# A change to a kernel

A Trainium2 kernel in Tile. Each change is traced through the code before it is run; then its result is given, and at the end why.

## The inputs

From the reference program:

~~~python
D_MODEL = 1024
BATCH = 1
SEQ = 512
DEPTH = 1
MEM_LEN = 256
A_HEADS = 8
A_HEAD_DIM = 64
A_WIDTH = A_HEADS * A_HEAD_DIM
MOBA_BLOCK = 256
MOBA_TOPK = 3
Q_BLOCK = 128
G_HEADS = 4
G_WIDTH = D_MODEL - A_WIDTH
G_HEAD_V = G_WIDTH // G_HEADS
G_KEY_WIDTH = G_WIDTH // 2
G_HEAD_K = G_KEY_WIDTH // G_HEADS
G_GATE_RANK = 16
G_GATE_NORM = 16.0
G_CHUNK = 64
MIX_WIDTH = A_WIDTH + G_WIDTH
IN_SPLITS = (A_WIDTH, A_WIDTH, A_WIDTH, G_KEY_WIDTH, G_KEY_WIDTH, G_WIDTH, G_GATE_RANK, G_WIDTH)
IN_COLS = 3 * A_WIDTH + 2 * G_KEY_WIDTH + G_WIDTH + G_GATE_RANK + G_WIDTH
X_HEADS = 4
X_HEAD_DIM = D_MODEL // X_HEADS
D_FF = 4 * D_MODEL
RP_BUCKETS = 32
RP_MAX_DIST = 128
EPS = 1e-6
GMLP_WIDTH = 512
GMLP_GROUPS = 4
GMLP_GROUP_DIM = GMLP_WIDTH // GMLP_GROUPS
CHUNK = 128
ATTN_PATTERNS = ((128, 1), (512, 4), (2048, 16))
N_ATTN_GROUPS = len(ATTN_PATTERNS)
HEADS_PER_GROUP = 4
HEAD_DIM = 128
ATTN_GROUP_WIDTH = HEADS_PER_GROUP * HEAD_DIM
ROPE_DIM = HEAD_DIM // 4
def setup_inputs(seed=0):
    out = dict(first_inputs(seed))
    for name, value in second_inputs(seed + 1).items():
        if name != "x":
            out[name + "_2"] = value
    return out
def setup_inputs(seed=0):
    import zlib
    import numpy as np
    out = dict(_drawn_inputs(seed))
    spreads = {}
    factors = {'norm_xattn': 8.0,
     'norm_mem': 6.001,
     'b_gate_2': 8.0,
     'ln_v_bias_2': 5.854,
     'norm_mlp': 3.855}
    for name, (base, spread) in spreads.items():
        noise = np.random.default_rng([zlib.crc32(name.encode()), seed]).standard_normal(out[name].shape)
        drawn = base * np.exp(spread * noise) if base else spread * noise
        out[name] = __import__('jax').numpy.asarray(drawn.astype(out[name].dtype))
    for name, factor in factors.items():
        out[name] = (out[name] * factor).astype(out[name].dtype)
    return out
~~~

## The kernel

This version passes the check below. Parts that the changes do not touch are left out, as marked.

~~~python
import math
from contextlib import ExitStack
import numpy as np
import concourse.bass as bass
import concourse.tile as tile
from concourse import mybir
F32 = mybir.dt.float32
F32R = mybir.dt.float32r
BF16 = mybir.dt.bfloat16
U8 = mybir.dt.uint8
I32 = mybir.dt.int32
AF = mybir.ActivationFunctionType
ALU = mybir.AluOpType
AX = mybir.AxisListType
PSUM = bass.MemoryType.PSUM
DRAM = bass.MemoryType.DRAM
P = 128
T = 512
D = 1024
KT = 8
NC = 4
EPS = 1e-6
BIG = 1e30
N_U8 = 10
N_ST = 3
N_K4 = 8
N_K2 = 19
AHEAD = 1
LATE = 100
WARM = 12
LEVELS = (64, 32, 16, 8, 4, 2, 1)
def f32(ap):
    return ap.bitcast(F32)
class Event:
    def __init__(self):
        self.time = None
class Tokens:
    def __init__(self, n):
        self.n = n
class Threads:
    def __init__(self):
        self.t = 0.0
        self.list = []
        self.n = 0
    def spawn(self, gen, prio):
        self.n += 1
        self.list.append([prio, self.n, gen, self.t])
        self.list.sort(key=lambda x: x[:2])
    def fire(self, ev, lat=0.0):
        ev.time = self.t + lat
    def ready(self, w):
        if isinstance(w, Event):
            return math.inf if w.time is None else w.time
        if isinstance(w, Tokens):
            return 0.0 if w.n > 0 else math.inf
        if isinstance(w, (list, tuple)):
            if any(isinstance(x, Tokens) and x.n < w.count(x) for x in w):
                return math.inf
            return max(self.ready(x) for x in w)
        return w
# ... lines 61 to 80 left out
class Kernel:
    def __init__(self, tc, ctx, ins, out, dbg=None):
        self.tc, self.nc, self.I, self.out, self.dbg = tc, tc.nc, ins, out, dbg
        self.cp = ctx.enter_context(tc.tile_pool(name="cp", bufs=1))
        self.sb = ctx.enter_context(tc.tile_pool(name="sb", bufs=1))
        self.pp = ctx.enter_context(tc.tile_pool(name="pp", bufs=1, space=PSUM))
        self.dp = ctx.enter_context(tc.tile_pool(name="dp", bufs=1, space=DRAM))
        self.n = 0
        self.th = Threads()
        self.order = list(self.weight_order())
        self.loaded = []
    def name(self, s):
        self.n += 1
        return f"{s}_{self.n}"
    def u8(self, shape, dt=F32, name="u8"):
        return self.sb.tile(shape, dt, tag="u8", bufs=N_U8, name=self.name(name))
    def k4(self, shape, dt=F32, name="k4"):
        return self.sb.tile(shape, dt, tag="k4", bufs=N_K4, name=self.name(name))
    def k2(self, shape, dt=F32, name="k2"):
        return self.sb.tile(shape, dt, tag="k2", bufs=N_K2, name=self.name(name))
    def sm(self, shape, name="sm"):
        return self.sb.tile(shape, F32, tag="sm", bufs=40, name=self.name(name))
    def gain(self, src, width=D):
        g = (self.k4 if width > 512 else self.k2)([P, width], F32, "gain")
        self.nc.sync.dma_start(g, self.I[src].partition_broadcast(P))
        return g
    def psum(self, tag, n, shape):
        return self.pp.tile(list(shape), F32, tag=tag, bufs=n, name=self.name(tag))
    def acc(self, shape=(P, 512)):
        return self.psum("acc", 4, shape)
    def tr(self, shape=(P, 512)):
        return self.psum("tr", 2, shape)
    def aux(self, shape=(P, 512)):
        return self.psum("aux", 2, shape)
    def dump(self, name, ap):
        if self.dbg is not None and name in self.dbg:
            self.nc.sync.dma_start(self.dbg[name], f32(ap) if ap.dtype == F32R else ap)
# ... lines 118 to 139 left out
    def mlp_order(self, s):
        def up(e):
            return [(f"w_up{s}", 2 * e + i, KT, 256) for i in range(2)]
        yield from up(0)
        for e in range(8):
            if e < 7:
                yield from up(e + 1)
            yield f"w_down{s}", e, 4, 512
            yield f"w_down{s}", 8 + e, 4, 512
    def weight_ahead(self, n):
        while self.order and len(self.loaded) < n:
            o = self.order.pop(0)
            self.loaded.append((o[:2], self.load(*o)))
    def load(self, key, idx, nk, w, after=None):
# ... lines 154 to 158 left out
        for a in range(0, nk, step):
            s = slice(a, min(a + step, nk))
            st = self.sb.tile([P, s.stop - a, w], F32, tag="st", bufs=N_ST, name=self.name("st"))
# ... lines 162 to 168 left out
    def weight(self, key, idx):
        self.weight_ahead(1 + AHEAD)
        got, w = self.loaded.pop(0)
        assert got == (key, idx), (got, key, idx)
        return w
    def mm(self, ps, lhsT, rhs, start, stop):
        n = math.prod(rhs.shape[1:])
        m = math.prod(lhsT.shape[1:])
        if rhs.dtype == F32R:
            self.th.t += max(n, 256) / 2400 + 0.003
        else:
            self.th.t += max(n * 4 / 2400, 2 * m / 1200) + 0.003
        self.nc.tensor.matmul(ps, lhsT, rhs, start=start, stop=stop)
    def mm3(self, ps, lh, ll, rh, rl, start, stop):
        self.mm(ps, lh, rh, start, False)
        self.mm(ps, lh, rl, False, False)
        self.mm(ps, ll, rh, False, stop)
    def transpose(self, ps, src):
        self.th.t += 0.11
        self.nc.tensor.transpose(ps, src, self.ident)
    def split(self, src, hi, lo):
        self.nc.scalar.activation(hi, src, AF.Copy)
        self.nc.vector.tensor_sub(lo, src, f32(hi))
    def rstd(self, ss, width, n, eps=EPS):
        nc = self.nc
        v = self.sm([P, width], "var")
        nc.gpsimd.tensor_scalar(v, ss, 1.0 / n, eps, op0=ALU.mult, op1=ALU.add)
        r = self.sm([P, width], "rstd")
        nc.gpsimd.tensor_tensor(r, v, self.mhalf[:, :width], op=ALU.pow)
        return r
    def norm(self, src, gain, out):
        nc = self.nc
        ss = self.sm([P, 1], "ss")
        nc.scalar.activation(self.junk, src, AF.Square, accum_out=ss)
        r = self.rstd(ss, 1, D)
        nc.vector.scalar_tensor_tensor(out, src, r, gain, op0=ALU.mult, op1=ALU.mult)
    def to_T(self, src, nk, hi, lo):
        for k0 in range(0, nk, 4):
            ps = (self.aux if k0 else self.tr)([P, 4, P])
            for k in range(4):
                self.transpose(ps[:, k, :], src(k0 + k))
            self.split(ps, hi[:, k0 : k0 + 4, :], lo[:, k0 : k0 + 4, :])
    def norm_T(self, src, gain, hi, lo, ev, lat=3.5):
        xn = self.k4([P, D], F32, "xn")
        self.norm(src, gain, xn)
        yield lat
        self.to_T(lambda k: xn[:, self.cs(k)], KT, hi, lo)
        self.th.fire(ev, 1.7)
    def cs(self, c):
        return slice(c * P, (c + 1) * P)
    def tm(self, ps, lhs, w, k0=0, first=True, last=True):
        n = sum(hi.shape[1] for hi, _ in w)
        k = 0
        for hi, lo in w:
            for j in range(hi.shape[1]):
                self.mm3(ps, *lhs(k0 + k), hi[:, j, :], lo[:, j, :], first and k == 0, last and k == n - 1)
                k += 1
    def a_chunk(self, c):
        return lambda k: (self.ah[:, k, self.cs(c)], self.al[:, k, self.cs(c)])
    def fm(self, ps, unit, m, rhs, n=KT):
        hi, lo = unit
        for k in range(n):
            self.mm3(ps, hi[:, k, self.cs(m)], lo[:, k, self.cs(m)], *rhs(k), k == 0, k == n - 1)
    def a_all(self, s=slice(0, T)):
        return lambda k: (self.ah[:, k, s], self.al[:, k, s])
    def fm_halves(self, units, h):
        ps = [self.acc() for _ in range(2 * len(units))]
        for hf in range(2):
            yield [h[2 * hf], h[2 * hf + 1]]
            s = slice(256 * hf, 256 * hf + 256)
            for i, p in enumerate(ps):
                self.fm(p[:, s], units[i // 2], i % 2, self.a_all(s))
                yield
        return ps
    def consts(self):
        nc, I, cp = self.nc, self.I, self.cp
        self.ident = cp.tile([P, P], F32, name="ident")
        self.mhalf = cp.tile([P, 16], F32, name="mhalf")
        nc.gpsimd.memset(self.mhalf, -0.5)
        self.ones = cp.tile([P, P], F32, name="ones")
        nc.gpsimd.memset(self.ones, 1.0)
        self.junk = cp.tile([P, D], BF16, name="junk")
# ... lines 251 to 254 left out
        self.ah = cp.tile([P, KT, T], F32R, name="ah")
        self.al = cp.tile([P, KT, T], F32R, name="al")
        self.x = [None] * NC
    def run(self):
        self.consts()
        self.th.spawn(self.main(), 9)
        self.th.run()
        assert not self.order and not self.loaded
    def main(self):
        yield from self.block1_mix()
        yield from self.block1_rest()
        yield from self.block2_mix()
        yield from self.block2_rest()
    def block1_mix(self):
        nc, I, th = self.nc, self.I, self.th
# ... lines 270 to 273 left out
        def x_piece(j):
            st = self.k4([P, 2, T], F32, "xT")
            nc.sync.dma_start(st, I["x_T"][j].rearrange("p (a t) -> p a t", a=2))
            for i in range(2):
                k = 2 * j + i
                nc.scalar.activation(self.ah[:, k, :], st[:, i, :], AF.Copy, scale=gm[:, k : k + 1])
                nc.vector.scalar_tensor_tensor(self.al[:, k, :], st[:, i, :], gm[:, k : k + 1], f32(self.ah[:, k, :]),
                                               op0=ALU.mult, op1=ALU.subtract)
                th.fire(ex[k])
        def after(i):
            if i < 2:
                x_piece(i + 1)
                if i == 1:
                    x_piece(3)
# ... lines 288 to 307 left out
        for c in range(NC):
            nc.scalar.activation(glr[:, c, :], ps[c][:, :16], AF.Copy, scale=rs[:, c : c + 1])
            nc.scalar.activation(va[:, c, 0:248], ps[c][:, 16:264], AF.Copy, scale=rs[:, c : c + 1])
        w = self.weight("w_in_a", 1)
        for c in range(NC):
            ps = (self.aux if c < 2 else self.tr)()
            self.tm(ps[:, :264], self.a_chunk(c), [w])
            nc.scalar.activation(va[:, c, 248:512], ps[:, :264], AF.Copy, scale=rs[:, c : c + 1])
        self.spread(rsb, rs, NC)
        self.rs, self.rsb = rs, rsb
# ... lines 318 to 343 left out
        def mix_T(c):
            yield eo + eg + [win]
            self.to_T(src(c), KT, self.ah[:, :, self.cs(c)], self.al[:, :, self.cs(c)])
            th.fire(mix[c], 1.7)
# ... lines 348 to 351 left out
    def spread(self, out, rs, n):
        nc = self.nc
        ps = self.aux()
        for c in range(n):
            d = self.k2([P, P], F32, "dg")
            nc.vector.tensor_scalar(d, self.ident, rs[:, c : c + 1], None, op0=ALU.mult)
            self.mm(ps[:, self.cs(c)], self.ones, d, True, True)
        nc.scalar.activation(out, ps[:, : n * P], AF.Copy)
# ... lines 360 to 372 left out
    def tm256(self, u, func, out):
        w = self.weight("w_in_u", u)
        for c2 in range(2):
            ps = self.acc([P, 2, 256])
            for cc in range(2):
                self.tm(ps[:, cc, :], self.a_chunk(2 * c2 + cc), [w])
                yield
            for cc in range(2):
                c = 2 * c2 + cc
                self.nc.scalar.activation(out[:, c, :], ps[:, cc, :], func, scale=self.rs[:, c : c + 1])
    def rel_bias(self):
        nc, I = self.nc, self.I
# ... lines 385 to 395 left out
        gd = self.dp.tile([8, 640], F32, name="gd")
        nc.sync.dma_start(gd, mk)
        self.rd = self.dp.tile([8, P * 639], F32, name="rd")
        nc.sync.dma_start(self.rd.rearrange("h (p l) -> h p l", l=639), gd[:, None, :639].to_broadcast([8, P, 639]))
    def moba(self, pr, q, k, ev, va, oa, done):
# ... lines 401 to 407 left out
        for hh in range(2):
# ... lines 409 to 419 left out
        def item(c, hh):
# ... lines 421 to 428 left out
            nc.vector.tensor_tensor_reduce(
                out=p[:, :n], in0=s[:, :n], in1=bias[:, hh, 384 - P * c : 512], scale=1.0, scalar=3.0e38,
                op0=ALU.add, op1=ALU.min, accum_out=mn)
            nc.scalar.activation(p[:, :n], p[:, :n], AF.Exp, bias=mn, scale=-1.0, accum_out=l8[:, c, hh : hh + 1])
            yield 0.3 + n * 1.1e-3
            self.t_aux.n += 1
# ... lines 435 to 456 left out
                                    r8[:, :, :, None].to_broadcast([P, NC, 2, 64]), op=ALU.mult)
            th.fire(done, 1.5)
        for c in range(NC):
            for hh in range(2):
                th.spawn(item(c, hh), 3)
    def gla_consts(self, glr):
        nc, I = self.nc, self.I
        self.wg = self.sb.tile([16, 256], F32, tag="wgate", name="wgate")
        nc.sync.dma_start(self.wg, I["w_gate_up"])
        self.bg = self.sm([P, 2], "bgate")
        nc.sync.dma_start(self.bg, I["b_gate"])
        self.ones2 = self.sm([P, 2], "ones2")
        nc.sync.dma_start(self.ones2, I["c_ones2"])
        self.rst = self.k2([P, T], F32, "rst")
        nc.sync.dma_start(self.rst, I["c_reset"])
        self.gm = self.sb.tile([P, 5, P], U8, tag="gmask", name="gmask")
        gm = self.k4([P, 5, P], I32, "gmask32")
        nc.sync.dma_start(gm, I["c_gmask"])
        nc.vector.tensor_copy(self.gm, gm)
        self.gn = self.sb.tile([P, P], F32, tag="gn", name="gn")
        nc.sync.dma_start(self.gn, I["g_norm"].partition_broadcast(P))
        self.gT = self.k2([16, T], F32, "glrT")
        self.e_gT = Event()
        def tr():
            yield 2.0
            yield self.t_tr
            gps = self.tr()
            for c in range(NC):
                self.transpose(gps[:16, self.cs(c)], glr[:, c, :])
            nc.vector.tensor_copy(self.gT, gps[:16, :])
            yield 0.8
            self.t_tr.n += 1
            self.th.fire(self.e_gT)
        self.th.spawn(tr(), 2)
    def gla(self, pr, q, k, ev, vr, evr, og, done):
        nc = self.nc
        at = self.k4([P, 2, T], F32, "AT")
        nc.gpsimd.memset(at, 0.0)
        yield [self.e_gT, self.t_aux]
        b = self.k2([P, T], F32, "bcum")
        e = self.k2([P, T], F32, "lse")
        ps = self.aux()
        self.mm(ps, self.wg[:, self.cs(pr)], self.gT, True, True)
        nc.vector.tensor_scalar(b, ps, self.bg[:, pr : pr + 1], 0.0, op0=ALU.add, op1=ALU.min)
        nc.scalar.activation(e, ps, AF.Abs, bias=self.bg[:, pr : pr + 1])
        nc.scalar.activation(e, e, AF.Exp, scale=-1.0)
        nc.scalar.activation(e, e, AF.Ln, bias=1.0)
        nc.vector.tensor_sub(e, b, e)
        nc.vector.tensor_tensor_scan(b, self.rst, e, 0.0, op0=ALU.mult, op1=ALU.add)
        yield 1.5
        self.t_aux.n += 1
        def prep(s):
            n = T // (2 * s)
            v = lambda a: a.rearrange("p (n two s) -> p n two s", two=2, s=s)
            xt = self.k2([P, T], F32, "glev")
            cb = v(b)[:, :, 0, s - 1 : s].to_broadcast([P, n, s])
            nc.vector.tensor_sub(v(xt)[:, :, 0, :], cb, v(b)[:, :, 0, :])
            nc.vector.tensor_sub(v(xt)[:, :, 1, :], v(b)[:, :, 1, :], cb)
            nc.scalar.activation(xt, xt, AF.Exp, scale=1.0 / 16)
            nc.gpsimd.tensor_mul(v(xt)[:, :, 0, :], v(xt)[:, :, 0, :], v(k)[:, :, 0, :])
            nc.vector.tensor_mul(v(xt)[:, :, 1, :], v(xt)[:, :, 1, :], v(q)[:, :, 1, :])
            return xt
        yield ev
        xts = [prep(LEVELS[0]), prep(LEVELS[1])]
        yield 8.0
        for hh in range(2):
            yield self.t_aux
            o = slice(64 * hh, 64 * hh + 64)
            ps = self.aux([P, NC, P])
            blocks = ((xts[0], 0, 64), (xts[1], 0, 32), (xts[1], 64, 32))
            for c in range(NC):
                for xt, j, s in blocks:
                    self.mm(ps[j : j + s, c, j + s : j + 2 * s], xt[o, c * P + j : c * P + j + s],
                            xt[o, c * P + j + s : c * P + j + 2 * s], True, True)
            a = at[:, hh, :].rearrange("p (c i) -> p c i", i=P)
            for xt, j, s in blocks:
                nc.vector.tensor_copy(a[j : j + s, :, j + s : j + 2 * s], ps[j : j + s, :, j + s : j + 2 * s])
            xts.append(prep(LEVELS[2 + hh]))
            yield 1.5
            self.t_aux.n += 1
        for li in range(2, len(LEVELS)):
            xt = xts[li]
            for hh in range(2):
                yield self.t_aux
                o = slice(64 * hh, 64 * hh + 64)
                ps = self.aux([P, NC, P])
                for c in range(NC):
                    self.mm(ps[:, c, :], xt[o, self.cs(c)], xt[o, self.cs(c)], True, True)
                nc.vector.copy_predicated(at[:, hh, :].rearrange("p (c i) -> p c i", i=P),
                                          self.gm[:, li - 2 : li - 1, :].to_broadcast([P, NC, P]), ps)
                if hh == 0 and li + 2 < len(LEVELS):
                    xts.append(prep(LEVELS[li + 2]))
                yield 1.5
                self.t_aux.n += 1
        x = self.k2([P, T], F32, "qkd")
        nc.gpsimd.tensor_mul(x, q, k)
        b3 = b.rearrange("p (n t) -> p n t", t=P)
        kd = self.k2([P, T], F32, "kd")
        nc.vector.tensor_sub(kd.rearrange("p (n t) -> p n t", t=P), b3[:, :, P - 1 : P].to_broadcast([P, NC, P]), b3)
        nc.scalar.activation(kd, kd, AF.Exp, scale=1.0 / 16)
        nc.gpsimd.tensor_mul(kd, kd, k)
        qe = b
        nc.scalar.activation(qe, b, AF.Exp, scale=1.0 / 16)
        eb = self.sm([P, NC], "eb")
        nc.vector.tensor_copy(eb, qe.rearrange("p (c t) -> p c t", t=P)[:, :, P - 1])
        nc.gpsimd.tensor_mul(qe, qe, q)
        yield 4.0
        yield self.t_tr
        dps = self.tr()
        for c in range(NC):
            self.mm(dps[:, 2 * c : 2 * c + 2], x[:, self.cs(c)], self.ones2, True, True)
        dg = self.sm([P, NC, 2], "diag")
        nc.vector.tensor_copy(dg.rearrange("p c h -> p (c h)"), dps[:, :8])
        yield 0.5
        self.t_tr.n += 1
        kdT = []
        for c in range(NC - 1):
            yield self.t_tr
            kt = self.tr()
            self.transpose(kt[:, :P], kd[:, self.cs(c)])
            kdT.append(self.k2([P, P], F32, "kdT"))
            nc.vector.tensor_copy(kdT[c], kt[:, :P])
            yield 0.5
            self.t_tr.n += 1
        yield evr
        vg, rg = vr
        sq = self.sm([P, NC, 2], "gss")
        S = None
        for c in range(NC):
            if c < NC - 1:
                yield self.t_aux
                us = self.aux()
                self.mm(us[:, :256], kdT[c], vg[:, c, :], True, True)
                sn = self.sb.tile([P, P], F32, tag="S", bufs=4, name=self.name("S"))
                for hh in range(2):
                    o = slice(64 * hh, 64 * hh + 64)
                    if c == 0:
                        nc.vector.tensor_copy(sn[o, :], us[o, self.cs(hh)])
                    else:
                        nc.vector.scalar_tensor_tensor(sn[o, :], S[o, :], eb[o, c : c + 1], us[o, self.cs(hh)],
                                                       op0=ALU.mult, op1=ALU.add)
                yield 1.0
                self.t_aux.n += 1
            yield self.t_aux
            ps = self.aux([P, 2, P])
            for hh in range(2):
                o = slice(64 * hh, 64 * hh + 64)
                if c > 0:
                    self.mm(ps[:, hh, :], qe[o, self.cs(c)], Sp[o, :], True, False)
                self.mm(ps[:, hh, :], at[:, hh, self.cs(c)], vg[:, c, self.cs(hh)], c == 0, True)
                nc.vector.scalar_tensor_tensor(og[:, c, hh, :], vg[:, c, self.cs(hh)], dg[:, c, hh : hh + 1], ps[:, hh, :],
                                               op0=ALU.mult, op1=ALU.add)
                nc.scalar.activation(self.junk[:, :P], og[:, c, hh, :], AF.Square, accum_out=sq[:, c, hh : hh + 1])
            if c < NC - 1:
                S = Sp = sn
            yield 1.0
            self.t_aux.n += 1
        r = self.rstd(sq.rearrange("p c h -> p (c h)"), 8, P)
        of, rf = og.rearrange("p c h d -> p (c h) d"), rg.rearrange("p c (h d) -> p (c h) d", d=P)
        nc.gpsimd.tensor_tensor(rf, rf, self.gn[:, None, :].to_broadcast([P, 8, P]), op=ALU.mult)
        nc.gpsimd.tensor_tensor(rf, rf, r[:, :, None].to_broadcast([P, 8, P]), op=ALU.mult)
        nc.gpsimd.tensor_mul(of, of, rf)
        self.th.fire(done, 9.0)
    def mem_norm(self):
        nc, I, th = self.nc, self.I, self.th
        g = self.gain("norm_mem")
        mh = self.u8([P, KT, 256], F32R, "mh")
        ml = self.u8([P, KT, 256], F32R, "ml")
        em = [Event(), Event()]
        for c in range(2):
            mt = self.k4([P, D], F32, "mem")
            nc.sync.dma_start(mt, I["mem"][self.cs(c), :])
            th.spawn(self.norm_T(mt, g, mh[:, :, self.cs(c)], ml[:, :, self.cs(c)], em[c], 6.0), 4)
        self.mT = mh, ml
        return em
    def mem_kv(self, em):
        mh, ml = self.mT
        yield em
        self.kv = []
        for h in range(4):
            t = self.u8([P, 4, 2, 256], F32R, "kv")
            w = self.weight("w_xk", h)
            ps = self.acc([P, 2, 256])
            for m in range(2):
                self.fm(ps[:, m, :], w, m, lambda k: (mh[:, k, :], ml[:, k, :]))
                yield
            self.split(ps, t[:, 0], t[:, 1])
            w = self.weight("w_xv", h)
            ps = self.acc([P, 2, 256])
            for c in range(2):
                self.tm(ps[:, c, :], lambda k: (mh[:, k, self.cs(c)], ml[:, k, self.cs(c)]), [w])
                yield
            self.split(ps, t[:, 2], t[:, 3])
            self.kv.append(t)
    def block1_rest(self):
        nc, I, th = self.nc, self.I, self.th
        h2 = [Event() for _ in range(NC)]
        g = None
        for b in range(2):
            w = [self.weight("w_out", 2 * b + i) for i in range(2)]
            if b == 0:
                for c in range(NC):
                    self.x[c] = self.k4([P, D], F32, "x")
                    nc.sync.dma_start(self.x[c], I["x"][self.cs(c), :])
            else:
                g = self.gain("norm_xattn")
            for c in range(NC):
                if b == 0:
                    yield self.mix[c]
                ps = self.acc()
                self.tm(ps, self.a_chunk(c), w)
                self.add_x(c, b, ps)
                if b == 1:
                    th.spawn(self.norm_T(self.x[c], g, self.ah[:, :, self.cs(c)], self.al[:, :, self.cs(c)], h2[c]), 1)
                yield
        self.dump("x1", self.x[3])
        o, eo = [], []
        for h in range(4):
            if h == 0:
                w = [self.weight("w_xq", i) for i in range(2)]
                ps = yield from self.fm_halves(w, h2)
            elif h > 1:
                w.append(self.weight("w_xq", h))
            q = []
            for m in range(2):
                if h > 1:
                    ps.append(self.acc())
                    self.fm(ps[2 * h + m], w[h], m, self.a_all())
                p = ps[2 * h + m]
                qt = [self.k2([P, T], F32R, "qx") for _ in range(2)]
                nc.scalar.activation(qt[0], p, AF.Copy, scale=-1.0 / 16)
                nc.vector.scalar_tensor_tensor(qt[1], p, -1.0 / 16, f32(qt[0]), op0=ALU.mult, op1=ALU.subtract)
                q.append(qt)
                yield
            ev, eq = Event(), Event()
            th.fire(eq, 1.3)
            o.append([])
            eo.append(ev)
            th.spawn(self.xattn(q, self.kv[h], eq, o[h], ev), 2)
        h3 = [Event() for _ in range(NC)]
        lhs = lambda c: lambda k: (o[k // 2][0][:, k % 2, self.cs(c)], o[k // 2][0][:, 2 + k % 2, self.cs(c)])
        for kh in range(2):
            w = [None, None]
            order = [(c, b) for b in range(2) for c in range(NC)] if kh == 0 else [(c, b) for c in range(NC) for b in range(2)]
            for c, b in order:
                if w[b] is None:
                    w[b] = self.weight("w_xo", 2 * b + kh)
                yield eo[2 * kh : 2 * kh + 2]
                ps = self.acc()
                self.tm(ps, lhs(c), w[b : b + 1], 4 * kh)
                self.add_x(c, b, ps)
                if kh == 1 and (c, b) == (0, 0):
                    g = self.gain("norm_mlp")
                if kh == 1 and b == 1:
                    th.spawn(self.norm_T(self.x[c], g, self.ah[:, :, self.cs(c)], self.al[:, :, self.cs(c)], h3[c]), 1)
                yield
        self.dump("x2", self.x[3])
        gs = []
        self.xd = self.dp.tile([T, D], F32, name="xd")
        self.h4 = [Event() for _ in range(NC)]
        def done(c, b):
            if (c, b) == (0, 0):
                gs.extend((self.gain("norm_final"), self.gain("norm_mix_pre_2")))
            if b == 1:
                th.spawn(self.norm2(c, *gs, self.h4[c]), 1)
        yield from self.mlp("", h3, lambda e, c, b, ps: self.add_x(c, b, ps), done)
    def norm2(self, c, g1, g2, ev):
        nc, x = self.nc, self.x[c]
        v = self.k4([P, D], F32, "v2")
        xn = v
        ss = self.sm([P, 2], "ss")
        nc.scalar.activation(self.junk, x, AF.Square, accum_out=ss[:, 0:1])
        nc.vector.tensor_mul(v, x, g1)
        nc.scalar.activation(self.junk, v, AF.Square, scale=1.0 / 32, accum_out=ss[:, 1:2])
        r1 = self.rstd(ss[:, 0:1], 1, D)
        r2 = self.sm([P, 1], "r2")
        nc.gpsimd.tensor_mul(r2, ss[:, 1:2], r1)
        nc.gpsimd.tensor_scalar(r2, r2, r1, EPS, op0=ALU.mult, op1=ALU.add)
        nc.gpsimd.tensor_tensor(r2, r2, self.mhalf[:, :1], op=ALU.pow)
        nc.gpsimd.tensor_mul(r2, r2, r1)
        nc.scalar.activation(x, v, AF.Copy, scale=r1)
        nc.sync.dma_start(self.xd[self.cs(c), :], x)
        if c == 3:
            self.dump("b1", x)
        nc.vector.scalar_tensor_tensor(xn, v, r2, g2, op0=ALU.mult, op1=ALU.mult)
        yield 6.0
        self.to_T(lambda k: xn[:, self.cs(k)], KT, self.ah[:, :, self.cs(c)], self.al[:, :, self.cs(c)])
        self.th.fire(ev, 1.7)
    def add_x(self, c, b, ps):
        s = slice(512 * b, 512 * b + 512)
        self.nc.vector.tensor_add(self.x[c][:, s], self.x[c][:, s], ps)
    def xattn(self, q, kv, ev, out, done):
        nc = self.nc
        p = self.k4([P, NC, 256], F32, "px")
        l4 = self.sm([P, 4], "l4")
        yield [ev, self.t_aux, self.t_aux]
        for cp in range(2):
            s = self.aux([P, 2, 256])
            mn = self.sm([P, 2], "mn2")
            for cc in range(2):
                for m in range(2):
# ... lines 758 to 760 left out
            for cc in range(2):
                c = 2 * cp + cc
                nc.scalar.activation(p[:, c, :], s[:, cc, :], AF.Exp, bias=mn[:, cc : cc + 1], scale=-1.0, accum_out=l4[:, c : c + 1])
            r = self.sm([P, 2], "r2")
            s2 = slice(2 * cp, 2 * cp + 2)
            nc.vector.reciprocal(r, l4[:, s2])
# ... lines 767 to 796 left out
        def evac(e, ps):
            r = self.k2([P, T], F32, "relu")
            nc.scalar.activation(r, ps, AF.Relu)
            nc.gpsimd.tensor_mul(r, r, r)
            t = [self.k2([P, T], F32R, "hid") for _ in range(2)]
            self.split(r, *t)
            hid.setdefault(e, []).append(t)
        def up(e):
            w = [self.weight(f"w_up{sfx}", 2 * e + i) for i in range(2)]
            if e == 0:
                for ps in (yield from self.fm_halves(w, h)):
                    evac(e, ps)
                return
            for m in range(4):
                ps = self.acc()
                self.fm(ps, w[m // 2], m % 2, self.a_all())
                evac(e, ps)
                yield
# ... lines 815 to 830 left out
    def block2_mix(self):
        nc, I, th = self.nc, self.I, self.th
        rope = self.k4([32, 2, T], F32, "rope")
        nc.sync.dma_start(rope, I["c_rope"].rearrange("p (a t) -> p a t", a=2))
        ma = self.k4([P, 3, 256], F32, "maskA")
        nc.sync.dma_start(ma, I["c_maska"].rearrange("p (a t) -> p a t", a=3))
        mb = self.sb.tile([P, 256], F32, tag="maskB", name="maskB")
        nc.sync.dma_start(mb, I["c_maskb"])
        i4 = self.sb.tile([P, 36], F32, tag="i4", name="i4")
        nc.sync.dma_start(i4, I["c_i4"])
        yb, ey = None, []
        for i in range(4):
# ... lines 843 to 847 left out
            ey.append(Event())
            th.spawn(self.dilated(i, ev, *qk, v0, v12, ma, mb, i4, *yb, ey[i]), 2)
        ya, ea = yield from self.gmlp()
        bg = self.sm([P, 16], "bg2")
# ... lines 852 to 868 left out
            for n, y in enumerate((ya, yb)):
                ps = self.acc()
                self.fm(ps, w[n], m % 4, lambda k: (y[0][:, k, :], y[1][:, k, :]), 4)
                t = gt[8 * n + m]
                nc.vector.tensor_mul(t, t, ps)
                yield
            nc.gpsimd.tensor_add(t, t, gt[m])
            self.split(t, self.ah[:, m, :], self.al[:, m, :])
        self.dump("mgh", self.ah)
        yield 0.0
    def heads_qk(self, i, rope):
        nc, I = self.nc, self.I
        tiles = []
        C, S = rope[:, 0, :], rope[:, 1, :]
        same = lambda a: a
        first = i == 0
        if first:
            w = [self.weight("w_in_2f", 2 + u) for u in range(2)]
            pss = yield from self.fm_halves(w, self.h4)
        for m in range(6):
            if first and m < 4:
                ps = pss[m]
            else:
                if m % 2 == 0:
                    w = self.weight("w_in_2f", 2 + 3 * i + m // 2)
                ps = self.acc()
                self.fm(ps, w, m % 2, self.a_all())
                yield
            isq, g = m < 3, m % 3
            sc = -1.0 / math.sqrt(128.0) if isq else 1.0
            t = self.k2([P, T], F32, "qkr")
            if g == 0 and not isq:
                parts = [(slice(0, 448), slice(64, 512)), (slice(448, 512), slice(0, 64))]
                src = dst = same
            else:
                parts = [(slice(0, T), slice(0, T))]
                if g == 0:
                    src = lambda a: a.rearrange("p (b w r) -> p b r w", b=4, r=4)
                    dst = lambda a: a.rearrange("p (b r w) -> p b r w", b=4, r=4)
                else:
                    src = lambda a: a.rearrange("p (l r) -> p r l", r=4)
                    dst = lambda a: a.rearrange("p (r l) -> p r l", r=4)
            for d, s in parts:
                nc.scalar.activation(dst(t[:, d]), src(ps[:, s]), AF.Copy, scale=sc)
            sh = self.k2([32, T], F32, "shuf")
            nc.vector.stream_shuffle(sh, t[0:32, :], [(n + 16) % 32 for n in range(32)])
            for d, s in parts:
                nc.gpsimd.tensor_mul(dst(sh[:, d]), dst(sh[:, d]), src(S[:, s]))
                nc.gpsimd.tensor_mul(dst(t[0:32, d]), dst(t[0:32, d]), src(C[:, s]))
            nc.vector.tensor_add(t[0:32, :], t[0:32, :], sh)
            if g == 0:
                x = [self.k2([P, T], F32R, "qk0") for _ in range(2)]
                self.split(t, *x)
                tiles.append(x)
            else:
                tiles.append(t)
        ev = Event()
        self.th.fire(ev, 6.0)
        q0, q1, q2, k0, k1, k2 = tiles
        return (q0, k0, (q1, q2), (k1, k2)), ev
    def heads_v(self, hp):
        nc, I = self.nc, self.I
        v0 = self.u8([P, 2, NC, 256], F32R, "v0")
        v12 = self.u8([P, 2, NC, 256], F32, "v12")
        rot = [self.k4([P, KT, P], F32R, "rot") for _ in range(2)]
        for t, a in zip(rot, (self.ah, self.al)):
            nc.gpsimd.tensor_copy(t[:, :, 0:64], f32(a[:, :, 448:512]))
            nc.gpsimd.tensor_copy(t[:, :, 64:128], f32(a[:, :, 0:64]))
        for g in range(3):
            w = self.weight("w_in_2v", 3 * hp + g)
            for j2 in range(2):
                ps = self.acc([P, 2, 256])
                for jj in range(2):
                    j = 2 * j2 + jj
                    s = slice(64 + P * j, 192 + P * j) if g == 0 else slice(j, None, 4)
                    lhs = (lambda k: (rot[0][:, k, :], rot[1][:, k, :])) if g == 0 and j == 3 else self.a_all(s)
                    self.tm(ps[:, jj, :], lhs, [w])
                    yield
                s = slice(2 * j2, 2 * j2 + 2)
                if g == 0:
                    self.split(ps, v0[:, 0, s, :], v0[:, 1, s, :])
                else:
                    nc.vector.tensor_copy(v12[:, g - 1, s, :], ps)
        return v0, v12
    def gmlp(self):
        nc, I, th = self.nc, self.I, self.th
        vln = self.u8([P, NC, 512], F32, "vln")
        lg = self.gain("ln_v_gain_2", 512)
        lb = self.gain("ln_v_bias_2", 512)
        w = [self.weight("w_in_2t", i) for i in range(2)]
        for c in range(NC):
            ps = self.acc()
            self.tm(ps, self.a_chunk(c), w)
            v = vln[:, c, :]
            nc.scalar.activation(v, ps, AF.Gelu_apprx_tanh)
            st = self.sm([P, 6], "bnst")
            nc.vector.bn_stats(st, v)
            mv = self.sm([P, 2], "bnmv")
            nc.vector.bn_aggr(mv, st)
            rs = self.rstd(mv[:, 1:2], 1, 1.0)
            nc.vector.tensor_scalar(v, v, mv[:, 0:1], rs, op0=ALU.subtract, op1=ALU.mult)
            nc.gpsimd.tensor_mul(v, v, lg)
            nc.vector.tensor_add(v, v, lb)
            yield
        wsp = self.k2([P, 4, P], F32, "wsp")
        nc.sync.dma_start(wsp, I["w_spatial_2"].rearrange("s (g t) -> s g t", g=4))
        bsp = self.k2([P, 4, P], F32, "bsp")
        nc.sync.dma_start(bsp.rearrange("p g t -> p (g t)"), I["b_spatial_2"].partition_broadcast(P))
        ya = [self.u8([P, 4, T], F32R, "ya") for _ in range(2)]
        ea = []
        def spatial(g, u, ev):
            yield 6.0
            yield self.t_aux
            ps = self.aux([P, NC, P])
            for c in range(NC):
                self.mm(ps[:, c, :], vln[:, c, self.cs(g)], wsp[:, g, :], True, True)
            t = self.k2([P, NC, P], F32, "sv")
            nc.vector.tensor_tensor(t, ps, bsp[:, g : g + 1, :].to_broadcast([P, NC, P]), op=ALU.add)
            tf = t.rearrange("p c t -> p (c t)")
            nc.gpsimd.tensor_mul(tf, tf, u)
            self.split(tf, ya[0][:, g, :], ya[1][:, g, :])
            th.fire(ev, 4.0)
            yield 1.0
            self.t_aux.n += 1
        for g in range(4):
            if g % 2 == 0:
                w = self.weight("w_in_2f", g // 2)
            ps = self.acc()
            self.fm(ps, w, g % 2, self.a_all())
            u = self.k2([P, T], F32, "uT")
            nc.scalar.activation(u, ps, AF.Gelu_apprx_tanh)
            ea.append(Event())
            th.spawn(spatial(g, u, ea[g]), 3)
            yield
        return ya, ea
    def dilated(self, i, ev, q0, k0, q12, k12, v0, v12, ma, mb, i4, ybh, ybl, done):
        nc = self.nc
        st = self.sm([P, 2, 8], "stats")
        yield ev
        pa = self.k4([P, 4, 256], F32, "pA")
        pb = self.k4([P, 4, 256], F32, "pB")
        k0j = [k0[x].rearrange("p (j n) -> p j n", n=P) for x in range(2)]
        yield [self.t_aux, self.t_aux]
        for b2 in range(2):
            s = self.aux([P, 2, 256])
            for bb in range(2):
                b = 2 * b2 + bb
                js = slice(0, 4, 3) if b == 0 else slice(b - 1, b + 1)
                self.mm3(s[:, bb, :].rearrange("p (j n) -> p j n", n=P), q0[0][:, self.cs(b)], q0[1][:, self.cs(b)],
                         k0j[0][:, js, :], k0j[1][:, js, :], True, True)
                nc.vector.tensor_tensor_reduce(
                    out=pa[:, b, :], in0=s[:, bb, :], in1=ma[:, (0, 1, 1, 2)[b], :], scale=1.0, scalar=3.0e38,
                    op0=ALU.add, op1=ALU.min, accum_out=st[:, 0, b : b + 1])
                nc.scalar.activation(pa[:, b, :], pa[:, b, :], AF.Exp, bias=st[:, 0, b : b + 1], scale=-1.0,
                                     accum_out=st[:, 1, b : b + 1])
            yield 0.3
        yield 1.0
        self.t_aux.n += 2
        yield [self.t_aux, self.t_aux]
        for r2 in range(2):
            s = self.aux([P, 2, 256])
            for rr in range(2):
                r = 2 * r2 + rr
                for g in range(2):
                    self.mm(s[:, rr, self.cs(g)], q12[g][:, self.cs(r)], k12[g][:, self.cs(r)], True, True)
                nc.vector.tensor_tensor_reduce(
                    out=pb[:, r, :], in0=s[:, rr, :], in1=mb, scale=1.0, scalar=3.0e38,
                    op0=ALU.add, op1=ALU.min, accum_out=st[:, 0, 4 + r : 5 + r])
                nc.scalar.activation(pb[:, r, :], pb[:, r, :], AF.Exp, bias=st[:, 0, 4 + r : 5 + r], scale=-1.0,
                                     accum_out=st[:, 1, 4 + r : 5 + r])
            yield 0.3
        xr = self.k2([P, 4, 2, 2, 4], F32, "xr")
        for d in range(2):
            nc.vector.tensor_tensor(
                xr[:, :, d, :, :],
                st[:, :, 4 * d : 4 * d + 4].rearrange("p v y -> p y v")[:, :, :, None].to_broadcast([P, 4, 2, 4]),
                i4[:, None, None, 32:36].to_broadcast([P, 4, 2, 4]), op=ALU.mult)
        yield 1.5
        self.t_aux.n += 2
        yield 1.2
        yield self.t_tr
        xs = self.tr()
        for y in range(4):
            self.mm(xs[32 * y : 32 * y + 32, 0:16], i4[:, 0:32], xr[:, y].rearrange("p d v a -> p (d v a)"), True, True)
        x = self.sm([P, 2, 8], "xstats")
        xv = xs[:, 0:16].rearrange("p (d v a) -> p v d a", d=2, v=2)
        nc.vector.tensor_copy(x[:, :, 0:4], xv[:, :, 1, :])
        nc.vector.tensor_copy(x[:, :, 4:8], xv[:, :, 0, :])
        f = self.sm([P, 2, 8], "fac")
        mj = self.sm([P, 8], "mj")
        nc.vector.tensor_tensor(mj, st[:, 0, :], x[:, 0, :], op=ALU.min)
        nc.vector.tensor_sub(f[:, 0, :], mj, st[:, 0, :])
        nc.vector.tensor_sub(f[:, 1, :], mj, x[:, 0, :])
        nc.scalar.activation(f, f, AF.Exp)
        z = self.sm([P, 2, 8], "zz")
        nc.vector.tensor_mul(z[:, 0, :], f[:, 0, :], st[:, 1, :])
        nc.vector.tensor_mul(z[:, 1, :], f[:, 1, :], x[:, 1, :])
        nc.vector.tensor_add(z[:, 0, :], z[:, 0, :], z[:, 1, :])
        nc.vector.reciprocal(z[:, 0, :], z[:, 0, :])
        nc.vector.tensor_mul(f[:, 0, :], f[:, 0, :], z[:, 0, :])
        nc.vector.tensor_tensor(pb, pb, f[:, 0, 4:8, None].to_broadcast([P, 4, 256]), op=ALU.mult)
        nc.vector.tensor_tensor(pa, pa, f[:, 0, 0:4, None].to_broadcast([P, 4, 256]), op=ALU.mult)
        yield 1.0
        self.t_tr.n += 1
        yield 3.5
        pt = self.k4([P, 4, 256], F32, "pbT")
        yield [self.t_tr, self.t_tr]
        for r2 in range(2):
            ps = self.tr([P, 2, 256])
            for rr in range(2):
                for g in range(2):
                    self.transpose(ps[:, rr, self.cs(g)], pb[:, 2 * r2 + rr, self.cs(g)])
            nc.scalar.activation(pt[:, 2 * r2 : 2 * r2 + 2, :], ps, AF.Copy)
            yield 0.2
        yield 0.8
        self.t_tr.n += 2
        ph = self.k4([P, 4, 256], F32R, "paTh")
        pl = self.k4([P, 4, 256], F32R, "paTl")
        pairs = (((0, 0), (1, 0)), ((1, 1), (2, 0)), ((2, 1), (3, 0)), ((0, 1), (3, 1)))
        yield [self.t_tr, self.t_tr]
        for j2 in range(2):
            ps = self.tr([P, 2, 256])
            for jj in range(2):
                for n, (b, slot) in enumerate(pairs[2 * j2 + jj]):
                    self.transpose(ps[:, jj, self.cs(n)], pa[:, b, self.cs(slot)])
            self.split(ps, ph[:, 2 * j2 : 2 * j2 + 2, :], pl[:, 2 * j2 : 2 * j2 + 2, :])
            yield 0.2
        y = self.acc()
        y4 = y.rearrange("p (b n) -> p b n", n=P)
        y5 = y.rearrange("p (b r w) -> p b r w", b=4, r=4)
        for g in range(2):
            for r in range(4):
                self.mm(y5[:, :, r, :], v12[:, g, r, self.cs(i % 2)],
                        pt[:, r, self.cs(g)].rearrange("p (b w) -> p b w", b=4), r == 0 and g == 0, False)
        yield 1.0
        self.t_tr.n += 2
        for j in range(4):
            bs = slice(j, j + 2) if j < 3 else slice(0, 4, 3)
            self.mm3(y4[:, bs, :], v0[:, 0, j, self.cs(i % 2)], v0[:, 1, j, self.cs(i % 2)],
                     ph[:, j, :].rearrange("p (a n) -> p a n", n=P), pl[:, j, :].rearrange("p (a n) -> p a n", n=P), False, j == 3)
        yh = ybh[:, i, :].rearrange("p (b w r) -> p b r w", b=4, r=4)
        yl = ybl[:, i, :].rearrange("p (b w r) -> p b r w", b=4, r=4)
        nc.scalar.activation(yh, y5, AF.Copy)
        nc.vector.tensor_sub(yl, y5, f32(yh))
        self.th.fire(done, 1.5)
    def block2_rest(self):
        nc, I, th = self.nc, self.I, self.th
        ss = self.sm([P, NC, 2], "ss2")
        h = [Event() for _ in range(NC)]
        def finish(c, ps):
            t = self.k4([P, D], F32, "post")
            s1 = self.sm([P, 1], "ss1")
            nc.gpsimd.tensor_add(s1, ss[:, c, 0:1], ss[:, c, 1:2])
            r = self.rstd(s1, 1, D)
            for b in range(2):
                s = slice(512 * b, 512 * b + 512)
                nc.vector.scalar_tensor_tensor(t[:, s], ps[b], r, gpost[:, s], op0=ALU.mult, op1=ALU.mult)
            nc.vector.tensor_add(self.x[c], self.x[c], t)
            yield from self.norm_T(self.x[c], gpre, self.ah[:, :, self.cs(c)], self.al[:, :, self.cs(c)], h[c], 6.5)
        w = [None, None]
        for c in range(NC):
            self.x[c] = self.k4([P, D], F32, "x")
            nc.sync.dma_start(self.x[c], self.xd[self.cs(c), :])
            ps = [self.acc(), self.acc()]
            for b in range(2):
                if c == 0:
                    w[b] = [self.weight("w_out_2", 2 * b + i) for i in range(2)]
                self.tm(ps[b], self.a_chunk(c), w[b])
                nc.scalar.activation(self.junk[:, :512], ps[b], AF.Square, accum_out=ss[:, c, b : b + 1])
                yield
            if c == 0:
                gpost = self.gain("norm_mix_post_2")
                gpre = self.gain("norm_mlp_pre_2")
            th.spawn(finish(c, ps), 1)
            yield
        self.dump("x4", self.x[3])
        gs = []
        ac = [self.u8([P, 2, D], F32, "acc2") for _ in range(2)]
        def add(e, c, b, ps):
            a = ac[c // 2][:, c % 2, 512 * b : 512 * b + 512]
            if e == 0:
                nc.vector.tensor_copy(a, ps)
            else:
                nc.vector.tensor_add(a, a, ps)
        fs = self.sm([P, NC, 2], "fss")
        us = {}
        def done(c, b):
            if (c, b) == (0, 0):
                gs.append(self.gain("norm_mlp_post_2"))
            s = slice(512 * b, 512 * b + 512)
            a = ac[c // 2][:, c % 2, :]
            nc.scalar.activation(self.junk[:, s], a[:, s], AF.Square, accum_out=fs[:, c, b : b + 1])
            if b == 0:
                us[c] = self.k4([P, D], F32, "fin")
            u = us[c]
            nc.vector.tensor_mul(u[:, s], a[:, s], gs[0][:, s])
            if b == 0:
                return
            s1 = self.sm([P, 1], "fs1")
            nc.gpsimd.tensor_add(s1, fs[:, c, 0:1], fs[:, c, 1:2])
            r = self.rstd(s1, 1, D)
            for s in (slice(0, 512), slice(512, 1024)):
                nc.vector.scalar_tensor_tensor(u[:, s], u[:, s], r, self.x[c][:, s], op0=ALU.mult, op1=ALU.add)
                nc.sync.dma_start(self.out[self.cs(c), s], u[:, s])
        yield from self.mlp("_2", h, add, done)
def body(tc, ins, out, dbg=None, upto=2):
    with ExitStack() as ctx:
        Kernel(tc, ctx, ins, out, dbg).run()
def _units_t(w, n=512, kh=4):
    K, N = w.shape
    return w.reshape(K // (P * kh), kh, P, N // n, n).transpose(3, 0, 2, 1, 4).reshape(-1, P, kh * n)
def _units_f(w, n=256):
    K, N = w.shape
    return w.reshape(K // P, P, N // n, n).transpose(2, 1, 0, 3).reshape(-1, P, (K // P) * n)
def _buckets():
    d = np.arange(512)
    large = 16 + (np.log(np.maximum(d, 1).astype(np.float32) / np.float32(16))
                  / np.float32(math.log(128 / 16)) * np.float32(16)).astype(np.int32)
    return np.where(d < 16, d, np.minimum(large, 31))
def prep(inp):
# ... lines 1189 to 1252 left out
    rc = lambda j: (64 + P * j + pos) % T
    ma = []
    for b, js in ((0, (0, 3)), (1, (0, 1)), (3, (2, 3))):
        key = np.concatenate([rc(j) for j in js])
        ma.append(np.abs((P * b + off)[:, None] - key[None]) > 64)
    r["c_maska"] = (np.concatenate(ma, 1) * BIG).astype(f)
    dl = pos[:, None] - pos[None]
    r["c_maskb"] = (np.concatenate([np.abs(dl) > 64, dl % 4 != 0], 1) * BIG).astype(f)
    r["c_i4"] = np.concatenate([pos[:, None] % 32 == np.arange(32)[None], pos[:, None] // 32 == np.arange(4)[None]], 1).astype(f)
    return {k: np.ascontiguousarray(v) for k, v in r.items()}
def kernel(**inputs):
# ... lines 1264 to 1267 left out
    for name, a in prep(inputs).items():
        arrays[f"in_{name}"] = a
        ins[name] = nc.dram_tensor(f"in_{name}", a.shape, mybir.dt.from_np(a.dtype), kind="ExternalInput").ap()
    out = nc.dram_tensor("out_0", (T, D), F32, kind="ExternalOutput").ap()
# ... lines 1272 to 1276 left out
~~~

## The check

Each version is built for the chip and then run in the instruction-level simulator with its race detector on. The run must end, and the outputs must be finite and agree with the reference within bounds. A version can fail by a data race, a semaphore race, a deadlock, NaN or inf, wrong values, a read of memory that it has not written, or a refusal by the build. The simulator fills memory that was never written with NaN and refuses most reads of bytes that still belong to an earlier tile. Tile gives a tile its slot at its first write; tiles of one tag take their slots in the order in which the code first writes them, while other ready work may be reordered; a deadlock over slots is found when the kernel is built. The race detector takes semaphore waits and drains, with what follows from them, as order. Queue order serves between TensorE's matmuls and transposes, except in the row-tile case below; on another engine it does not order a compute instruction's write after an earlier compute instruction's read, whatever the distance. It also counts as data races, when nothing orders them, two engines on one PSUM bank and 32-partition quadrant, reads included; two matmuls from different row tiles of one tiling mode into one bank and quadrant; and two Pool instructions in which different Q7 cores both read or both write the same 16 partitions, the cores being counted from each operand's start partition. A wait on an engine's compute instruction covers its earlier compute instructions. Most reads of SBUF or PSUM bytes last written under another tensor's name are refused, padding included.

## Change 1, to the kernel above

~~~diff
--- before.py
+++ after.py
@@ -604,6 +604,7 @@
                 if c > 0:
                     self.mm(ps[:, hh, :], qe[o, self.cs(c)], Sp[o, :], True, False)
                 self.mm(ps[:, hh, :], at[:, hh, self.cs(c)], vg[:, c, self.cs(hh)], c == 0, True)
+            for hh in range(2):
                 nc.vector.scalar_tensor_tensor(og[:, c, hh, :], vg[:, c, self.cs(hh)], dg[:, c, hh : hh + 1], ps[:, hh, :],
                                                op0=ALU.mult, op1=ALU.add)
                 nc.scalar.activation(self.junk[:, :P], og[:, c, hh, :], AF.Square, accum_out=sq[:, c, hh : hh + 1])
@@ -1016,8 +1017,9 @@
                 js = slice(0, 4, 3) if b == 0 else slice(b - 1, b + 1)
                 self.mm3(s[:, bb, :].rearrange("p (j n) -> p j n", n=P), q0[0][:, self.cs(b)], q0[1][:, self.cs(b)],
                          k0j[0][:, js, :], k0j[1][:, js, :], True, True)
+            for b in (2 * b2, 2 * b2 + 1):
                 nc.vector.tensor_tensor_reduce(
-                    out=pa[:, b, :], in0=s[:, bb, :], in1=ma[:, (0, 1, 1, 2)[b], :], scale=1.0, scalar=3.0e38,
+                    out=pa[:, b, :], in0=s[:, b % 2, :], in1=ma[:, (0, 1, 1, 2)[b], :], scale=1.0, scalar=3.0e38,
                     op0=ALU.add, op1=ALU.min, accum_out=st[:, 0, b : b + 1])
                 nc.scalar.activation(pa[:, b, :], pa[:, b, :], AF.Exp, bias=st[:, 0, b : b + 1], scale=-1.0,
                                      accum_out=st[:, 1, b : b + 1])
@@ -1031,8 +1033,9 @@
                 r = 2 * r2 + rr
                 for g in range(2):
                     self.mm(s[:, rr, self.cs(g)], q12[g][:, self.cs(r)], k12[g][:, self.cs(r)], True, True)
+            for r in (2 * r2, 2 * r2 + 1):
                 nc.vector.tensor_tensor_reduce(
-                    out=pb[:, r, :], in0=s[:, rr, :], in1=mb, scale=1.0, scalar=3.0e38,
+                    out=pb[:, r, :], in0=s[:, r % 2, :], in1=mb, scale=1.0, scalar=3.0e38,
                     op0=ALU.add, op1=ALU.min, accum_out=st[:, 0, 4 + r : 5 + r])
                 nc.scalar.activation(pb[:, r, :], pb[:, r, :], AF.Exp, bias=st[:, 0, 4 + r : 5 + r], scale=-1.0,
                                      accum_out=st[:, 1, 4 + r : 5 + r])
~~~

### Trace

1. Hunks in order.
- `gla`: the `hh` loop is split. All matmuls into `ps = self.aux([P, 2, P])` come first, then the VectorE reads into `og` and the Squares into `sq`. One PSUM tile of tag "aux", 1 KiB per partition, padded to one bank.
- `dilated`, `b2` loop: both `mm3` groups into `s` (aux, [P, 2, 256], 2 KiB) now precede the reduces and Exps. `bb` becomes `b % 2`.
- `dilated`, `r2` loop: the four matmuls into `s` now precede the reduces. `rr` becomes `r % 2`.

2. Indices in `dilated`. For b2=0, b runs 0, 1 and `b % 2` gives 0, 1. For b2=1, b runs 2, 3 and gives 0, 1, matching `b = 2 * b2 + bb`. The same holds for r. `pa`, `pb`, `st` and `ma` are indexed by b or r as before.

3. Written-bits in the `b2` loop. Does the second `start=True` spoil the first group? `mm3(..., True, True)` for bb=0 runs three matmuls into columns 0..255 and finishes. The group for bb=1 then clears the bits of the bank and writes columns 256..511. The Trainium skill, "PSUM — Partial Sum Buffer", says this flag clears bits and not data, so columns 0..255 still hold their sum when the reduce reads them. No later matmul adds to them.

4. Row tiles in `dilated`. `q0`, `k0`, `q12` and `k12` come from `self.k2([P, T], ...)` and are used on all 128 partitions. Every matmul into `s` contracts over the full array, so there is one row tile and TensorE queue order serves. In the `r2` loop each matmul is a whole group on its own 128 columns (0, 128, 256, 384). The reads come from VectorE alone, after the writes to the same tile, which Tile orders. Both hunks close.

5. Slots. No tile is created or moved across a `yield`, and the first write of each aux tile is the same matmul as before. `st`, `pa`, `pb`, `og` and `sq` get their first writes in unchanged relative order within each tag. Space is unchanged and no new slot cycle follows.

6. `gla`, trip c=0. `if c > 0` is false. TensorE runs `at[:, 0, 0:128]` into `ps[:, 0, :]` and `at[:, 1, 0:128]` into `ps[:, 1, :]`, each with start and stop true and 128 rows. One row tile, disjoint columns, nothing accumulates across them. The second loop does not use `o`, so the stale name is harmless.

7. `gla`, trip c=1, values. TensorE order:
- M1: `qe[0:64, 128:256]` with `Sp[0:64, :]` into columns 0..127, start.
- M2: `at[:, 0, ...]` into columns 0..127, accumulate, stop.
- M3: `qe[64:128, 128:256]` with `Sp[64:128, :]` into columns 128..255, start.
- M4: `at[:, 1, ...]` into columns 128..255, accumulate, stop.
M3 clears the bits after M2 has finished its group, and M4 adds onto bits that M3 set. In program order the sums are right.

8. `gla`, trip c=1, ordering. M1 contracts over partitions 0..63 and M3 over 64..127. The Trainium skill, "TensorE: Matmul & The Clock Gate", says the row position follows the operands' start partition, so these are two row tiles of the same 64-row mode. Both outputs are 128 partitions wide, in one bank, covering all four quadrants. The PSUM page states that different row tiles may not access one bank at once and that software must synchronise them.

9. What ordered M1 and M3 before? The `scalar_tensor_tensor` of hh=0 read `ps[:, 0, :]` between M2 and M3. It waited on M2, which covers M1. Tile serialises two engines on one bank within a tile, so M3 waited on that read. The links M2 to VectorE and VectorE to M3 were semaphore waits.

10. What orders them now? The read has moved after M4. Between these two TensorE writes into one tile Tile gives queue order only, and the check excludes queue order across row tiles of one tiling mode in one bank and quadrant. Does M2 bridge the gap? M2 sits between them only by queue position, with no wait attached on M1's completion. Do M3's inputs bring a wait? `Sp` is the `sn` of trip 0 and `qe` is older still; both precede M1. M4's inputs `at` and `vg` are also older. No printed line makes M3 wait for M1. Trips c=2 and c=3 repeat the pattern, for every call of `gla`.

11. Contrast. The earlier 64-row matmuls on `xt[o, ...]` take a fresh `self.aux` tile per `hh`, so no tile there receives both row tiles. After the change, `ps` in the final loop does.

12. Weighing. The two `dilated` hunks hold, values in `gla` are right in program order, and the build has nothing new to refuse. The fault left is M1 against M3 in one bank and quadrant at c=1, present on every schedule. The open point is whether the detector treats the full-array M2 as separating them; the stated rule names no such order. The forecast is a data race reported as a PSUM bank conflict.

Verdict before the run: it fails with a data race (chance of passing: 24 in 100).

### Result

The version failed with a data race.

~~~text
PsumBankConflict: PSUM bank conflict (core 0): PE WRITE(aux_280_1648) and the earlier PE WRITE(aux_280_1648) both use PSUM bank 0, partitions 0-31, and nothing orders them: the earlier instruction is PE instruction #923 and engine PE is only synchronized with PE instructions through #909. PSUM collision: two Tensor Engine matmuls from different row tiles (stationary operands at SBUF partitions 0 and 64, tiling mode 64x128) write the same PSUM bank quadrant (partitions 0-127 and 0-127) without ordering. The PE array runs different row tiles of one tiling mode concurrently; on trn2 this is NRT error 1004 (PSUM_COLLISION) at 4 or more fp32 columns per matmul and silently wrong sums at 1-2 columns.
Prior Instruction I-1649 :  PE Matmult wait:S[DVE_49]>=147 out=[dt.float32@aux_280_1648_set:[[256, 128], [1, 128]]] in=[dt.float32@S_266_1541_set:[[128, 64], [1, 128]], dt.float32@bcum_85_565_set+128:[[512, 64], [1, 128]]] start_tensor_calc=True stop_tensor_calc=False tile_size=(64, 128) tile_position=(0, 0) 
Current Instruction I-1651 :  PE Matmult out=[dt.float32@aux_280_1648_set+128:[[256, 128], [1, 128]]] in=[dt.float32@S_266_1541_set+8192:[[128, 64], [1, 128]], dt.float32@bcum_85_565_set+32896:[[512, 64], [1, 128]]] start_tensor_calc=True stop_tensor_calc=False tile_size=(64, 128) tile_position=(64, 0) 
~~~

## Trying a fix

Steps 8 to 10 found this fault. I-1649 is M1, tile_position (0, 0); I-1651 is M3, (64, 0), writing `aux_280_1648` at +128. PE instruction #923 lies beyond the synchronized #909. Each row tile needs its own bank, which keeps the hoisted matmuls.

~~~diff
--- before.py
+++ after.py
@@ -599,12 +599,12 @@
                 self.t_aux.n += 1
             yield self.t_aux
-            ps = self.aux([P, 2, P])
+            ps = [self.aux([P, P]) for _ in range(2)]
             for hh in range(2):
                 o = slice(64 * hh, 64 * hh + 64)
                 if c > 0:
-                    self.mm(ps[:, hh, :], qe[o, self.cs(c)], Sp[o, :], True, False)
-                self.mm(ps[:, hh, :], at[:, hh, self.cs(c)], vg[:, c, self.cs(hh)], c == 0, True)
+                    self.mm(ps[hh], qe[o, self.cs(c)], Sp[o, :], True, False)
+                self.mm(ps[hh], at[:, hh, self.cs(c)], vg[:, c, self.cs(hh)], c == 0, True)
             for hh in range(2):
-                nc.vector.scalar_tensor_tensor(og[:, c, hh, :], vg[:, c, self.cs(hh)], dg[:, c, hh : hh + 1], ps[:, hh, :],
+                nc.vector.scalar_tensor_tensor(og[:, c, hh, :], vg[:, c, self.cs(hh)], dg[:, c, hh : hh + 1], ps[hh],
                                                op0=ALU.mult, op1=ALU.add)
                 nc.scalar.activation(self.junk[:, :P], og[:, c, hh, :], AF.Square, accum_out=sq[:, c, hh : hh + 1])
~~~

M1 and M3 now write two live tiles in different banks, and reuse of either slot waits for the VectorE read of the earlier tile. PSUM space is unchanged, since tag "aux" already has two bufs. The new risk is slots: two aux tiles under one `t_aux` token. Printed single-token holders read their tile before yielding, so no third stays live; left-out lines of `moba` could differ. Keeping the token count leaves the order of the threads as it was. Chance of passing: 87 in 100.

The patched version passed the check.

The pass confirms that separate banks for the two row tiles end the conflict; the patched version was not run on a chip. The patch cures the fault and keeps all three hunks of the change. A bank for each row tile is one cure and not the only one: a semaphore wait between M1 and M3, such as the moved read supplied, also orders them in one bank. It gives up room: each trip now fills both "aux" slots under one `t_aux` token, so another thread's aux tile must wait for a slot. The forecast's remark on `moba` rests on left-out lines.

## Why change 1 failed

The rule that decides is the message's own: row tiles of one tiling mode run concurrently and need an order on a shared bank quadrant. The Trainium skill, "PSUM — Partial Sum Buffer", leaves that synchronisation to software. Before the change the hh=0 `scalar_tensor_tensor` supplied it. For the chip the message names error 1004 at 4 or more columns, and these matmuls have 128 each; no chip run of the failing version is shown.

The trace in hindsight. Steps 8 to 10 decided it, and they hold. The last sentence of step 11 misleads: `ps` in the final loop receives both row tiles before the change as well, and what the change took away is the wait between them. Step 12's doubt is settled for the check: the full-array M2 between them does not count as order. The patched version keeps both `dilated` hunks, which agrees with steps 2 to 4 in the simulator. Step 4 took 128 partitions for `q0`, `k0`, `q12` and `k12` from `heads_qk`, while the code that hands them to `dilated` is partly in left-out lines. The message reports one pair, at c=1; the repeats at c=2 and c=3 in step 10 follow from the code and are not shown by the failing run.

To carry over. When a change moves PSUM reads from between matmuls to after them, check whether matmuls from different row tiles of one tiling mode (here with operands at start partitions 0 and 64) then write one bank and quadrant with only queue order between them. The moved read may have been the only semaphore chain across those row tiles.
